# A change to a kernel

A Trainium2 kernel in Tile. Each change is traced through the code before it is run; then its result is given, and at the end why.

## The inputs

From the reference program:

~~~python
D_MODEL = 1024
BATCH = 1
SEQ = 256
DEPTH = 1
ATT_HEADS = 8
ATT_HEAD_DIM = 128
ATT_WIDTH = ATT_HEADS * ATT_HEAD_DIM
MOBA_BLOCK = 256
MOBA_TOPK = 3
Q_CHUNK = 128
ROPE_THETA = 500000.0
ROPE_DIM = ATT_HEAD_DIM // 4
GDN_HEADS = 8
GDN_KDIM = 128
GDN_VDIM = 128
GDN_KWIDTH = GDN_HEADS * GDN_KDIM
GDN_VWIDTH = GDN_HEADS * GDN_VDIM
CONV_WIDTH = 4
GDN_CHUNK = 64
EPS = 1e-6
NEG = -1e30
IN_SPLITS = [ATT_WIDTH, ATT_WIDTH, ATT_WIDTH, ATT_WIDTH,
             GDN_KWIDTH, GDN_KWIDTH, GDN_VWIDTH, GDN_VWIDTH,
             GDN_HEADS, GDN_HEADS,
             D_MODEL, D_MODEL]
IN_COLS = int(sum(IN_SPLITS))
IN_OFFSETS = [int(o) for o in np.cumsum(IN_SPLITS)[:-1]]
PLE_DIM = 256
MLA_HEADS = 8
MLA_NOPE_DIM = 64
MLA_ROPE_DIM = 32
MLA_V_DIM = 64
Q_LORA_RANK = 384
KV_LORA_RANK = 256
SB_HEADS = 8
SB_HEAD_DIM = 64
MLA_WIDTH = MLA_HEADS * MLA_V_DIM
SB_WIDTH = SB_HEADS * SB_HEAD_DIM
MIX_WIDTH = MLA_WIDTH + SB_WIDTH
ROPE_THETA_2 = 10000.0
Q_BLOCK = 128
def setup_inputs(seed=0):
    out = dict(first_inputs(seed))
    for name, value in second_inputs(seed + 1).items():
        if name != "x":
            out[name + "_2"] = value
    return out
def setup_inputs(seed=0):
    import zlib
    import numpy as np
    out = dict(_drawn_inputs(seed))
    spreads = {}
    factors = {'b_router_2': 2.797, 'b_gu_2': 8.0, 'b_dn_2': 8.0, 'g_ple_2': 22.497}
    for name, (base, spread) in spreads.items():
        noise = np.random.default_rng([zlib.crc32(name.encode()), seed]).standard_normal(out[name].shape)
        drawn = base * np.exp(spread * noise) if base else spread * noise
        out[name] = __import__('jax').numpy.asarray(drawn.astype(out[name].dtype))
    for name, factor in factors.items():
        out[name] = (out[name] * factor).astype(out[name].dtype)
    return out
~~~

## The kernel

This version passes the check below. Parts that the changes do not touch are left out, as marked.

~~~python
from contextlib import ExitStack
import concourse.bass as bass
import concourse.tile as tile
from concourse import mybir
from concourse._compat import with_exitstack
F32 = mybir.dt.float32
F32R = mybir.dt.float32r
I32 = mybir.dt.int32
U32 = mybir.dt.uint32
AF = mybir.ActivationFunctionType
ALU = mybir.AluOpType
AX = mybir.AxisListType
P = 128
S = 256
D = 1024
# ... lines 16 to 18 left out
B = 16
# ... lines 20 to 47 left out
    off, at = {}, 0
# ... lines 49 to 55 left out
def tile_net(ctx: ExitStack, tc: tile.TileContext, a: dict, dbg=None):
    nc = tc.nc
    V, A, G, T, SY = nc.vector, nc.scalar, nc.gpsimd, nc.tensor, nc.sync
    dbg = dbg or {}
    cst = ctx.enter_context(tc.tile_pool(name="cst", bufs=1))
    st = ctx.enter_context(tc.tile_pool(name="st", bufs=1))
    sm = ctx.enter_context(tc.tile_pool(name="sm", bufs=4))
    hres = cst.tile([P, 2, D], F32, name="hres")
# ... lines 64 to 73 left out
    gmo = cst.tile([P, D], F32, name="gmo")
# ... lines 75 to 77 left out
    RAW, HL = 3, 2
    raws = [(st, "raw", RAW)]
    parts = [(st, HL)]
    count = [0, 0]
    def slots():
        return sum(n_ for _, _, n_ in raws)
    def load(src, kc, n, pool=None, rows="(k p) n -> p k n"):
        if pool is None:
            i = count[0] % slots()
            count[0] += 1
            for pool, name, nb in raws:
# ... lines 89 to 91 left out
        else:
            (pool, nb), name = pool, "raw"
        raw = pool.tile([P, 2048], F32, name=name, bufs=nb)
        SY.dma_start(raw[:, :kc * n].rearrange("p (k n) -> p k n", k=kc), src.rearrange(rows, p=P))
        return raw
    def piece(src, kc, n, raw=None, by=None):
        if raw is None:
            raw = load(src, kc, n)
        i = count[1] % sum(n_ for _, n_ in parts)
        count[1] += 1
        pool, nb = parts[0] if i < parts[0][1] else parts[1]
        hi = pool.tile([P, 2048], F32R, name="whi", bufs=nb)
        lo = pool.tile([P, 2048], F32R, name="wlo", bufs=nb)
        m = kc * n
        split(hi[:, :m], lo[:, :m], raw[:, :m], by)
        v = lambda t: t[:, :m].rearrange("p (k n) -> p k n", k=kc)
        return v(hi), v(lo)
# ... lines 109 to 115 stand in the diff
            if i < wide:
                hi, lo = r_ if isinstance(r_, tuple) else piece(None, 4, 512, r_)
                pcs.append([(hi[:, k], lo[:, k]) for k in range(4)])
            else:
                pcs.append([])
                for q in range(2):
                    h_ = w.tile([P, 2, 512], F32R, name="w4")
                    l_ = w.tile([P, 2, 512], F32R, name="w4")
                    split(h_, l_, r_[:, q * 1024:(q + 1) * 1024].rearrange("p (k n) -> p k n", k=2))
                    pcs[-1] += [(h_[:, k], l_[:, k]) for k in range(2)]
# ... lines 126 to 138 stand in the diff
        for k0 in range(0, nk, step):
            kc = min(step, nk - k0)
            hi, lo = piece(w[k0 * P:(k0 + kc) * P], kc, n, raw and raw[k0 // step])
            for t in range(2):
                ts = slice(t * P, (t + 1) * P)
                for k in range(kc):
                    first, last = k0 + k == 0, k0 + k == nk - 1
                    T.matmul(ps[t][:, :n], xh[:, k0 + k, ts], hi[:, k], start=first, stop=False)
                    T.matmul(ps[t][:, :n], xh[:, k0 + k, ts], lo[:, k], start=False, stop=False)
                    T.matmul(ps[t][:, :n], xl[:, k0 + k, ts], hi[:, k], start=False, stop=last)
                    yield 3 * n / 2400.0
        for t in range(2):
            evac(t, ps[t][:, :n])
        yield 0.0
    def proj_tok_first(pp, w, xh, xl, n, evac, between, raw=(None, None)):
        step = 2048 // n
        pcs = [piece(w[k0 * P:min(k0 + step, 8) * P], min(step, 8 - k0), n, raw[k0 // step]) for k0 in (0, step)]
        for t in range(2):
            ts = slice(t * P, (t + 1) * P)
            ps = pp.tile([P, 512], F32, name="pm")
            for k in range(8):
                hi, lo = (x_[:, k % step] for x_ in pcs[k // step])
                T.matmul(ps[:, :n], xh[:, k, ts], hi, start=k == 0, stop=False)
                T.matmul(ps[:, :n], xh[:, k, ts], lo, start=False, stop=False)
                T.matmul(ps[:, :n], xl[:, k, ts], hi, start=False, stop=k == 7)
            evac(t, ps[:, :n])
            if t == 0:
                between()
    def proj_T_g(pp, w, xh, xl, nk, evac, raw=None):
        ps = [pp.tile([P, 512], F32, name="pm") for _ in range(2)]
        for k0 in range(0, nk, 4):
            hi, lo = piece(w[k0 * P:(k0 + 4) * P], 4, 512, raw and raw[k0 // 4])
            for b in range(2):
                for j in range(2):
                    ns = slice((2 * b + j) * P, (2 * b + j + 1) * P)
                    o = ps[b][:, j * 256:(j + 1) * 256]
                    for k in range(4):
                        first = k0 + k == 0 and j == 0
                        last = k0 + k == nk - 1 and j == 1
                        T.matmul(o, hi[:, k, ns], xh[:, k0 + k], start=first, stop=False)
                        T.matmul(o, hi[:, k, ns], xl[:, k0 + k], start=False, stop=False)
                        T.matmul(o, lo[:, k, ns], xh[:, k0 + k], start=False, stop=last)
                    yield 1.3
        for b in range(2):
            evac(b, ps[b].rearrange("p (j t) -> p j t", j=2))
# ... lines 184 to 191 left out
    def together(fill, gens, per=2.5):
        gens = list(gens)
        while True:
# ... lines 195 to 201 left out
            while fill is not None and (t < per or not gens):
                r = next(fill, None)
                if r is None:
# ... lines 205 to 209 left out
            if fill is None and not gens:
# ... lines 211 to 214 left out
        def tile(self, shape, dt, name):
            return self.pool.tile(shape, dt, name=name, bufs=self.bufs[name])
    class Pair:
        def __init__(self, w):
            self.t = [w.tile([P, 4, S], F32R, name="w4") for _ in range(2)]
        def __getitem__(self, key):
            _, c, sl = key if len(key) == 3 else (*key, slice(None))
            return self.t[c // 4][:, c % 4, sl]
        def part(self, c0, n, sl=slice(None)):
            assert c0 // 4 == (c0 + n - 1) // 4
            return self.t[c0 // 4][:, c0 % 4:c0 % 4 + n, sl]
    class Room:
        def __init__(self):
            t = st.tile([P, 2048], F32R, name="raw", bufs=RAW)
# ... lines 229 to 231 left out
        def part(self, c0, n, sl=slice(None)):
# ... lines 233 to 238 left out
    def rsqrt(ss, n, scale, eps, name):
        t = sm.tile([P, 16], F32, name="rs_t")
        r = sm.tile([P, 16], F32, name=name)
        V.tensor_scalar(t[:, :n], ss, scale, eps, ALU.mult, ALU.add)
        G.tensor_tensor(r[:, :n], t[:, :n], cc("nhalf")[:, :n], ALU.pow)
# ... lines 244 to 251 left out
    def split(hi, lo, src, by=None):
        A.copy(hi, src)
        (by or V).tensor_tensor(lo, src, hi.bitcast(F32), ALU.subtract)
# ... lines 255 to 264 left out
    def norm_T(wk, pm, x, gname, xh, xl, tiles=(0, 1)):
        us = {}
        for t in tiles:
            ss = sm.tile([P, 1], F32, name="n_ss")
            u = us[t] = wk.tile([P, D], F32, name="w4")
            A.activation(u, x[:, t], AF.Square, accum_out=ss)
            r = rsqrt(ss, 1, 1.0 / D, EPS, "n_r")
            V.tensor_scalar(u, x[:, t], r[:, :1], None, ALU.mult)
        for t in tiles:
            for b in range(2):
                ps = pm.tile([P, 4, P], F32, name="pm")
# ... lines 276 to 279 left out
                ts = slice(t * P, (t + 1) * P)
                split(xh.part(4 * b, 4, ts), xl.part(4 * b, 4, ts), uT)
    def softmax_T(wk, pm, heads, qT, kT, scale, normalise, res, wp=None):
        rsum = sm.tile([P, 2, 4], F32, name="sf_r")
        p1 = (wp or wk).tile([P, 4, 256], F32, name="w4")
        p0 = (wp or wk).tile([P, 4, 256], F32, name="w4")
        for t in range(2):
# ... lines 287 to 289 left out
            ssum = sm.tile([P, 4], F32, name="sf_s")
            mx = sm.tile([P, 4], F32, name="sf_m")
            for b in range(t + 1):
                ps = pm.tile([P, per, kn], F32, name="pm")
# ... lines 294 to 298 left out
            V.tensor_reduce(mx, pr[:, :, :kn], AX.X, ALU.max)
            V.tensor_scalar(mx, mx, -scale, None, ALU.mult)
            for j in range(4):
                A.activation(pr[:, j, :kn], pr[:, j, :kn], AF.Exp, bias=mx[:, j:j + 1], scale=scale,
                             accum_out=ssum[:, j:j + 1])
# ... lines 304 to 310 left out
            ps = pm.tile([P, 4, P], F32, name="pm")
# ... lines 312 to 324 left out
    keep = Pool(ctx.enter_context(tc.tile_pool(name="keep", bufs=1)), w4=4)
    ORDER = "01kstvo"
    cp = ctx.enter_context(ExitStack())
    pp = cp.enter_context(tc.tile_pool(name="pp", bufs=4, space=bass.MemoryType.PSUM))
    with ExitStack() as c1:
        both = ctx.enter_context(tc.tile_pool(name="both", bufs=1))
        pm = c1.enter_context(tc.tile_pool(name="ps", bufs=4, space=bass.MemoryType.PSUM))
        c2 = c1.enter_context(ExitStack())
        wk = c2.enter_context(tc.tile_pool(name="wk", bufs=1))
# ... lines 334 to 336 left out
        ps = pm.tile([P, P], F32, name="pm")
        transpose(ps[:, :16], v0)
        V.tensor_copy(vT[:, :16], ps[:, :16])
        xh = Pair(w)
        xl = Pair(w)
        norm_T(w, pm, x, "pre_norm_w", xh, xl)
# ... lines 343 to 346 left out
        first = [load(w_in[k0 * P:(k0 + 4) * P, 4096:4608], 4, 512) for k0 in (0, 4)]
# ... lines 348 to 350 left out
        at = 0
# ... lines 352 to 357 left out
        ps = pm.tile([P, P], F32, name="pm")
# ... lines 359 to 366 left out
        def angles():
            posi = sm.tile([P, 2], I32, name="posi", bufs=1)
            SY.dma_start(posi, a["positions_2"].rearrange("o (t p) -> p (o t)", p=P))
            posf = sm.tile([P, 2], F32, name="posf", bufs=1)
            V.tensor_copy(posf, posi)
            ang = sm.tile([P, 2, 16], F32, name="ang", bufs=1)
            kk = sm.tile([P, 2, 16], F32, name="angk", bufs=1)
# ... lines 374 to 403 left out
        def decays():
            hi, lo = piece(w_in[:, 8192:8208], 8, 16)
            ps = pp.tile([16, 256], F32, name="pm")
            for k in range(8):
                T.matmul(ps, hi[:, k], xh[:, k], start=k == 0, stop=False)
                T.matmul(ps, hi[:, k], xl[:, k], start=False, stop=False)
                T.matmul(ps, lo[:, k], xh[:, k], start=False, stop=k == 7)
# ... lines 411 to 414 left out
            ps = pm.tile([P, 2, 16], F32, name="pm")
# ... lines 416 to 421 left out
            ea = sm.tile([P, 8], F32, name="ea")
            A.activation(ea, alog, AF.Exp)
            sp = sm.tile([P, 2, 8], F32, name="sp")
# ... lines 425 to 430 left out
            ps = pm.tile([P, 4, 8], F32, name="pm")
# ... lines 432 to 434 left out
            Gc = sm.tile([P, 8], F32, name="Gc")
# ... lines 436 to 441 left out
        def conv_half(hh, res):
            for i in range(3):
                cv = w.tile([P, 4, S], F32, name="w4")
                def ev(b, ps, i=i, cv=cv):
                    xpad = wk.tile([P, 2, 260], F32, name="xpad", bufs=2)
                    V.memset(xpad[:, :, 0:3], 0.0)
                    A.copy(xpad[:, :, 3:259], ps)
                    for j in range(2):
                        ct = i * 8 + hh * 4 + 2 * b + j
                        o = cv[:, 2 * b + j]
                        V.tensor_scalar(o, xpad[:, j, 3:259], vec("conv_w", 72 + ct), None, ALU.mult)
                        for tap in (2, 1, 0):
                            V.scalar_tensor_tensor(o, xpad[:, j, tap:tap + 256], vec("conv_w", tap * 24 + ct), o,
                                                   ALU.mult, ALU.add)
                    o = cv[:, 2 * b:2 * b + 2]
                    th = w.tile([P, 2, S], F32, name="w2")
                    A.activation(th, o, AF.Tanh, scale=0.5)
                    V.scalar_tensor_tensor(o, th, 1.0, o, ALU.add, ALU.mult)
                base = 4096 + i * 1024 + hh * 512
                yield from proj_T_g(pp, w_in[:, base:base + 512], xh, xl, 8, ev, first if hh == i == 0 else None)
# ... lines 462 to 479 left out
        def inverse(X, out):
            V.tensor_copy(out, cc("eyes")[:64].rearrange("p (r c) -> p r c", r=B))
            tmp = w.tile([P, B, B], F32, name="w1")[:64]
            for j in range(B - 1):
                n, m = B - 1 - j, j + 1
                o = out[:, m:, :m]
                V.tensor_tensor(tmp[:, :n, :m], bc(X[:, j, m:], m), bm(out[:, j, :m], n), ALU.mult)
                V.tensor_tensor(o, o, tmp[:, :n, :m], ALU.subtract)
        def four(f):
            ps = pm.tile([P, 4, P], F32, name="pm")
# ... lines 490 to 494 left out
        def gdn_half(hh, cq, ck, cv):
            hs = slice(hh * 4, hh * 4 + 4)
# ... lines 497 to 501 left out
            for t in range(2):
                ts = slice(t * P, (t + 1) * P)
# ... lines 504 to 512 left out
                for nm, src, sc in (("q", cq, P ** -0.5), ("k", ck, None)):
                    dst = tk[nm] = w.tile([P, 4, P], F32, name="w2")
                    ps = four(lambda j, o: transpose(o, src[:, j, ts]))
                    sq = w.tile([P, 4, P], F32, name="w2")
                    A.activation(sq, ps, AF.Square)
                    ss = sm.tile([P, 4], F32, name="l_ss")
                    V.tensor_reduce(ss, sq, AX.X, ALU.add)
# ... lines 520 to 525 left out
                V.tensor_tensor(kb, tk["k"], bc(bet[:, t, hs], P), ALU.mult)
                if t == 0:
                    V.tensor_tensor(kdec, tk["k"], bc(kdf[:, hs], P), ALU.mult)
                ps = four(lambda j, o: transpose(o, cv[:, j, ts]))
                V.tensor_tensor(vb[:, t], ps, bc(hbet[:, t, hs], P), ALU.mult)
                yield 0.0
                for src, dst in ((tk["k"], KT[:, :, ts]), (kb, KQ[t][:, :, 0]), (tk["q"], KQ[t][:, :, 1])):
# ... lines 533 to 536 left out
                for b in range(2):
                    ps = pm.tile([P, 2, 2, P], F32, name="pm")
                    for j in range(2):
                        T.matmul(ps[:, j], KT[:, 2 * b + j, ts], KQ[t][:, 2 * b + j], start=True, stop=True)
# ... lines 541 to 546 left out
            X = w.tile([P, B, B], F32, name="w1")[:64]
            SY.dma_start(X, blocks_of(whole))
            yield 0.0
            Y = w.tile([P, B, B], F32, name="w1")[:64]
            inverse(X, Y)
# ... lines 552 to 565 left out
            for li, s in enumerate(LEVELS):
                ev = [Ts[t].rearrange("p h (b o s) -> p h b o s", o=2, s=s)[:, :, :, 0] for t in range(2)]
                ys, pss = [], []
                for t in range(2):
                    ps = pm.tile([P, 4, 64], F32, name="pm")
                    for j in range(4):
                        T.matmul(ps[:, j], MT[t][:, j], ev[t][:, j], start=True, stop=True)
# ... lines 573 to 578 left out
                        ps = pm.tile([P, 4, 64], F32, name="pm")
# ... lines 580 to 583 left out
                for t in range(2):
                    ps = pm.tile([P, 4, 64], F32, name="pm")
                    for j in range(4):
                        T.matmul(ps[:, j], TT[t][:, j], ys[t][:, j], start=True, stop=True)
                    V.tensor_tensor(ev[t], ev[t], ps.rearrange("p h (b s) -> p h b s", s=s), ALU.subtract)
# ... lines 589 to 615 left out
            V.tensor_tensor(o[:, 1], ps, bc(expG[:, 1, hs], P), ALU.mult)
# ... lines 617 to 634 left out
        def attn_proj(hh, tok):
            for i, nm in enumerate("qkv"):
                z = w.tile([P, 2, 4, P], F32, name="w4")
                def ev(t, ps, z=z, nm=nm):
                    p3 = ps.rearrange("p (h d) -> p h d", h=4)
                    A.copy(z[:, t], p3)
                    if nm != "v":
                        rope(w, z[:, t, :, 0:32], p3[:, :, 0:32], cc("cosa")[:, t * 32:t * 32 + 32],
                             cc("sina")[:, t * 32:t * 32 + 32], 4)
# ... lines 644 to 646 left out
        def attn_half(hh, tok):
# ... lines 648 to 657 left out
            PT, _ = res[0]
# ... lines 659 to 664 left out
            ps = pm.tile([P, 4, P], F32, name="pm")
# ... lines 666 to 670 left out
        def z_half(base, hh, res):
            sz = w.tile([P, 4, S], F32, name="w4")
            def ev(b, ps):
                th = w.tile([P, 2, S], F32, name="w2")
                A.activation(th, ps, AF.Tanh, scale=0.5)
                V.scalar_tensor_tensor(sz[:, 2 * b:2 * b + 2], th, 1.0, ps, ALU.add, ALU.mult)
            yield from proj_T_g(pp, w_in[:, base + hh * 512:base + hh * 512 + 512], xh, xl, 8, ev)
            res.append(sz)
        def gate_half(br, hh, res):
            gt = w.tile([P, 4, S], F32, name="w4")
            def ev(b, ps):
                A.activation(gt[:, 2 * b:2 * b + 2], ps, AF.Tanh, scale=0.5)
# ... lines 683 to 690 left out
            ps = pm.tile([P, 2, 2, P], F32, name="pm")
# ... lines 692 to 724 left out
        for br, (sz, wn) in enumerate(((sza, "w_branch_a"), (szb, "w_branch_b"))):
# ... lines 726 to 729 left out
            for hh in range(2):
                def ev(b, ps, br=br, hh=hh):
                    g = gates[br * 2 + hh][:, 2 * b:2 * b + 2]
                    m = mg[hh][:, 2 * b:2 * b + 2]
                    if br == 0:
                        V.scalar_tensor_tensor(m, g, 1.0, ps, ALU.add, ALU.mult)
                    else:
                        V.scalar_tensor_tensor(g, g, 1.0, ps, ALU.add, ALU.mult)
                        V.tensor_tensor(m, m, g, ALU.add)
# ... lines 739 to 748 left out
        ssq = sm.tile([P, 2, 2], F32, name="po_ss")
        def ev(t, nh, ps):
            o = oo[t][:, nh * 512:nh * 512 + 512]
            A.copy(o, ps)
            j = w.tile([P, 512], F32, name="w2")
            A.activation(j, ps, AF.Square, accum_out=ssq[:, t, nh:nh + 1])
            if nh == 0:
                return
            s1 = sm.tile([P, 1], F32, name="po_s1")
            V.tensor_tensor(s1, ssq[:, t, 0:1], ssq[:, t, 1:2], ALU.add)
            r = rsqrt(s1, 1, 1.0 / D, EPS, "n_r")
            V.scalar_tensor_tensor(oo[t], oo[t], r[:, :1], pnw, ALU.mult, ALU.mult)
            V.tensor_tensor(hres[:, t], hres[:, t], oo[t], ALU.add)
            if t == 0:
                norm_T(w, pm, hres, "g_attn_2", xh, xl, (0,))
        xh = Pair(keep)
        xl = Pair(keep)
# ... lines 766 to 783 left out
        def latent(src, n, c0_, gname):
            for t in range(2):
                ts = slice(t * P, (t + 1) * P)
# ... lines 787 to 796 left out
                ps = pm.tile([P, 4, P], F32, name="pm")
# ... lines 798 to 801 left out
                split(lh.part(c0_, m, ts), ll.part(c0_, m, ts), uT[:, :m])
                yield 0.0
        def lora(g):
            def ev(t, ps):
                p3 = ps.rearrange("p (h d) -> p h d", h=4)
                q3 = qtok[t][:, 4 * g:4 * g + 4]
                A.copy(q3[:, :, 0:64], p3[:, :, 0:64])
                rope(w, q3[:, :, 64:96], p3[:, :, 64:96], c2f[:, t], s2f[:, t], 4)
            yield from proj_tok_g(pp, a["w_uq_2"][0][:, g * 384:(g + 1) * 384], lh, ll, 3, 384, ev)
# ... lines 811 to 814 left out
            yield from proj_tok_g(pp, a["w_ukv_2"][0][:, g * 512:(g + 1) * 512], View(lh, 4), View(ll, 4), 2, 512, ev2)
        def mla(g):
# ... lines 817 to 821 left out
                    ps = pm.tile([P, 4, P], F32, name="pm")
# ... lines 823 to 830 left out
                ps = pm.tile([P, 4, 64], F32, name="pm")
# ... lines 832 to 836 left out
            ready.append(g)
        SC = 64 ** -0.5
        uneg = w.tile([P, P], F32, name="w1")
        def stick(g, qsT, ksT):
# ... lines 841 to 845 left out
            for par in range(2):
                rs = slice(64 * par, 64 * par + 64)
                hs = slice(2 * par, 2 * par + 2)
                z0 = pm.tile([P, 2, S], F32, name="pm")
                z1 = pm.tile([P, 2, P], F32, name="pm")
# ... lines 851 to 856 left out
                for z, sp, ls in ((z0, sp0[:, hs], ls0[:, hs]), (z1, sp1[:, hs], ls1[:, hs])):
# ... lines 858 to 871 left out
                ps = pm.tile([P, 2, S], F32, name="pm")
# ... lines 873 to 877 left out
            ps = pm.tile([P, 4, P], F32, name="pm")
# ... lines 879 to 887 left out
            for t in range(2):
                ps = pm.tile([P, 4, 64], F32, name="pm")
                for j in range(4):
                    hs = slice((4 * g + j) * 64, (4 * g + j) * 64 + 64)
                    i = 2 * (j % 2) + j // 2
                    T.matmul(ps[:, j], ls0[:, i, t * P:(t + 1) * P], vs[0][:, 0, hs], start=True, stop=t == 0)
                    if t:
                        T.matmul(ps[:, j], ls1[:, i], vs[0][:, 1, hs], start=False, stop=True)
                A.copy(late[0][:, t, 4 * g:4 * g + 4], ps)
                yield 0.0
        wo, pcs, acc, turned, ready, vs = [], [], [], [], [], []
        def out_T(src, t, c0_, gname):
            ts = slice(t * P, (t + 1) * P)
            sf = src[:, t].rearrange("p h d -> p (h d)")
            sq = w.tile([P, 512], F32, name="w2")
            ss = sm.tile([P, 1], F32, name="n_ss")
            A.activation(sq, sf, AF.Square, accum_out=ss)
            r = rsqrt(ss, 1, 1.0 / 512, EPS, "n_r")
            V.tensor_scalar(sq, sf, r[:, :1], None, ALU.mult)
            ps = pm.tile([P, 4, P], F32, name="pm")
# ... lines 908 to 912 left out
            split(mh.part(c0_, 4, ts), ml.part(c0_, 4, ts), uT)
        def out_part(t, nh, hi, lo, c0_):
            ts = slice(t * P, (t + 1) * P)
            mh, ml = turned
            ps = acc[2 * t + nh]
            for k in range(4):
                T.matmul(ps, mh[:, c0_ + k, ts], hi[:, k], start=c0_ + k == 0, stop=False)
                T.matmul(ps, mh[:, c0_ + k, ts], lo[:, k], start=False, stop=False)
                T.matmul(ps, ml[:, c0_ + k, ts], hi[:, k], start=False, stop=c0_ + k == 7)
        def out_first():
            while len(ready) < 2:
                yield 0.0
            turned.extend(Pair(keep) for _ in range(2))
# ... lines 926 to 928 left out
            pcs.extend(piece(None, 4, 512, w_) for w_ in wo[:2])
            acc.extend(pp.tile([P, 512], F32, name="pm") for _ in range(4))
            for t in range(2):
                out_part(t, 0, *pcs[0], 0)
                yield 0.0
        def fill2():
            proj_tok_first(pp, w_in2[:, 0:384], xh, xl, 384, lambda t, ps: A.copy(cq[:, t], ps),
                           lambda: norm_T(w, pm, hres, "g_attn_2", xh, xl, (1,)))
            yield latent(cq, 384, 0, "g_cq_2")
            yield from proj_tok_g(pp, w_in2[:, 384:672], xh, xl, 8, 288, lambda t, ps: A.copy(ckv[:, t], ps))
# ... lines 939 to 942 left out
            yield from proj_T_g(pp, w_in2[:, 672:1184], xh, xl, 8, lambda b, ps: A.activation(qsT[:, 2 * b:2 * b + 2], ps, AF.Copy, scale=SC))
            for c_ in ORDER:
# ... lines 945 to 950 left out
                elif c_ == "k":
                    yield from proj_T_g(pp, w_in2[:, 1184:1696], xh, xl, 8, lambda b, ps: A.copy(ksT[:, 2 * b:2 * b + 2], ps))
                elif c_ == "v":
                    v_ = w.tile([P, 2, 512], F32, name="w4")
                    yield from proj_tok_g(pp, w_in2[:, 1696:2208], xh, xl, 8, 512, lambda t, ps: A.copy(v_[:, t], ps))
# ... lines 956 to 960 left out
                else:
                    wo.extend(rows_piece(a["w_o_2"][0], i) for i in (0, 2, 1, 3))
# ... lines 963 to 966 left out
        for t in range(2):
            out_part(t, 1, *pcs[1], 0)
        count[1] = 0
        rest = [piece(None, 4, 512, wo[2])]
        count[0] = 0
    RAW2 = 4
    raw2 = ctx.enter_context(tc.tile_pool(name="raw2", bufs=1))
    raws[:] = [(raw2, "raw", RAW2), (st, "raw", RAW), (raw2, "whi", 2), (raw2, "wlo", 2), (st, "whi", HL), (st, "wlo", HL)]
    parts.append((raw2, 2))
    NE = 32
# ... lines 977 to 979 left out
    EMB = 12
    def pieces(units):
        for i in range(len(units) + 1):
            if i < len(units):
                rs = [p["row"]() for p in units[i]["places"]]
                for k in range(8):
                    for r in rs:
                        yield wgu[bass.ds(r + k * P, P)], 1, 2 * D, "(k p) n -> p k n"
            if i:
                rs = [p["row"]() for p in units[i - 1]["places"]]
                for q in range(4):
                    for r in rs:
                        yield wdn[bass.ds(r + q * 2 * P, 2 * P)], 2, D, "(p k) n -> p k n"
            if i == EMB:
                yield a["w_ple_proj_2"][0], 2, D, "(k p) n -> p k n"
    def ahead_or_none(order):
        for src, kc, m, rows in order:
            return load(src, kc, m, None, rows), kc, m
    def ahead(order, n, pool=None):
        return [(load(src, kc, m, pool, rows), kc, m) for src, kc, m, rows in (next(order) for _ in range(n))]
    def in_register(ap):
        r = []
        def row():
            if not r:
                r.append(nc.values_load(ap, engines=[mybir.EngineType.SP], min_val=0, max_val=NE - 1) * D)
            return r[0]
        return row
    with ExitStack() as c3:
        kp = c3.enter_context(tc.tile_pool(name="kp", bufs=1))
# ... lines 1009 to 1028 left out
        def place(i):
# ... lines 1030 to 1032 left out
            return dict(v=v, g=col(gate, gp), bias=lambda: bguT[:, i],
                        row=(lambda: i * D) if i < NS else in_register(eidi[0:1, i:i + 1]))
# ... lines 1035 to 1040 left out
        with ExitStack() as c4:
            wk = c4.enter_context(tc.tile_pool(name="wk3", bufs=1))
            pm = c4.enter_context(tc.tile_pool(name="pm3", bufs=4, space=bass.MemoryType.PSUM))
            ones, ustr = cc("ones"), cc("ustr")
            places = [place(i) for i in range(NE)]
            units = [unit(places[:1], 0)]
            for i in range(1, NE):
                if len(units[-1]["places"]) == 1 and DBL not in (i, i - 1):
                    units[-1]["places"].append(places[i])
                else:
                    units.append(unit([places[i]], i))
            order = pieces(units)
            ready = ahead(order, RAW + RAW2 + 4)
            rr, ut = [], []
            us = [wk.tile([P, D], F32, name="u", bufs=2) for _ in range(2)]
            uTs = [wk.tile([P, 8, P], F32, name="uT", bufs=2) for _ in range(2)]
            ssq = sm.tile([P, 2, 2], F32, name="po_ss")
            def turn(t, b):
                hs = slice(b * 512, b * 512 + 512)
                ps = pm.tile([P, 4, P], F32, name="pm")
# ... lines 1061 to 1063 left out
                V.tensor_tensor(us[t][:, hs], hres[:, t, hs], gmo[:, hs], ALU.mult)
                sq = wk.tile([P, 512], F32, name="sq")
                A.activation(sq, hres[:, t, hs], AF.Square, accum_out=ssq[:, t, b:b + 1])
                if b:
                    s1 = sm.tile([P, 1], F32, name="po_s1")
                    V.tensor_tensor(s1, ssq[:, t, 0:1], ssq[:, t, 1:2], ALU.add)
                    rr.append(rsqrt(s1, 1, 1.0 / D, EPS, "n_r"))
            def choose(t):
                lg = lgs[t]
                ps = pm.tile([P, NE], F32, name="pm")
# ... lines 1074 to 1085 left out
            rest.append(piece(None, 4, 512, wo[3]))
# ... lines 1087 to 1100 left out
            ps = pm.tile([P, 3, NE], F32, name="pm")
# ... lines 1102 to 1109 left out
            for t in range(2):
                ut.append(keep.tile([P, D], F32, name="w4"))
                A.activation(ut[t], us[t], AF.Copy, scale=rr[t][:, :1])
        def gates():
            for t in range(2):
# ... lines 1115 to 1119 left out
                sg = kp.tile([P, 1], F32, name="sg", bufs=2)
                V.tensor_reduce(sg, lg, AX.X, ALU.add)
                V.reciprocal(sg, sg)
                V.tensor_scalar(gate[:, t], lg, sg, None, ALU.mult)
# ... lines 1124 to 1140 left out
        def changes():
            V.tensor_scalar(n0, o0, -1.0, 1.0, ALU.mult, ALU.add)
            for src, dst, own in ((vm_, vp, vo), (gate, gp, None)):
# ... lines 1144 to 1146 left out
                V.tensor_reduce(e, x2, AX.X, ALU.add)
# ... lines 1148 to 1154 left out
            x3 = wk.tile([P, NE, 16], F32, name="sw", bufs=4)
            V.tensor_tensor(x3, bguT, bc(o0, 16), ALU.mult)
            e = kp.tile([P, 16], F32, name="e16")
            V.tensor_reduce(e, x3.rearrange("p e c -> p c e"), AX.X, ALU.add)
# ... lines 1159 to 1163 left out
        def overflow():
# ... lines 1165 to 1169 left out
            cs = [ce, kp.tile([P, NE], F32, name="cs")]
            V.tensor_copy(cs[1], ov)
            for i in range(5):
                s_, d_ = cs[(i + 1) % 2], cs[i % 2]
# ... lines 1174 to 1181 left out
        wk = c3.enter_context(tc.tile_pool(name="wk4", bufs=1))
        ph = c3.enter_context(tc.tile_pool(name="ph", bufs=4, space=bass.MemoryType.PSUM))
        pm = c3.enter_context(tc.tile_pool(name="pm4", bufs=4, space=bass.MemoryType.PSUM))
        def mm(*x_, **y_):
            return tc.keep_in_program_order(T.matmul(*x_, **y_))
# ... lines 1187 to 1189 left out
        def gather(b):
# ... lines 1191 to 1199 left out
            for z in range(2):
                ps = pm.tile([P, 4, P], F32, name="pm")
                for c_ in range(4):
                    ds_ = slice((4 * z + c_) * P, (4 * z + c_ + 1) * P)
# ... lines 1204 to 1207 left out
        def scatter_rows(b):
# ... lines 1209 to 1215 left out
            ps = pm.tile([P, 2, P], F32, name="pm")
# ... lines 1217 to 1221 left out
            V.tensor_reduce(b["gs"], ps.rearrange("p t k -> p (t k)"), AX.X, ALU.add)
            yield
        def activation(b, z):
            kd = kind(b)
            n = 1 if kd == "single" else 2
            m = 8 // n
            if z < n:
                gl = []
                for i in range(2):
                    ps = pm.tile([P, m, 64 * n], F32, name="pm")
                    for c_ in range(m):
                        q, k = (z * m + c_) // 2, c_ % 2
                        h = b["hs"][i][:, q * 2 * P + k:(q + 1) * 2 * P:2]
                        if n == 1:
                            mm(ps[:, c_], h, cc("fold"), start=True, stop=True)
                        else:
                            turn_(ps[:, c_], h)
                    gl.append(ps)
                for i in range(2):
                    ps = gl[i]
                    g = gl[i] = wk.tile([P, m, 64 * n], F32, name="sw", bufs=4)
                    cs = slice(i * 8 + z * m, i * 8 + z * m + m)
                    if kd == "pair":
                        bi = bguT[:, b["at"]:b["at"] + 2, cs].rearrange("p e c -> p c e")
                        bi = bi[:, :, :, None].broadcast_to([P, m, 2, 64])
                        V.tensor_tensor(g.rearrange("p c (e s) -> p c e s", e=2), ps.rearrange("p c (e s) -> p c e s", e=2), bi, ALU.add)
                    else:
                        V.tensor_tensor(g, ps, bc(b["places"][0]["bias"]()[:, cs], 64 * n), ALU.add)
                    if i:
                        V.tensor_scalar(g, g, 7.0, -7.0, ALU.min, ALU.max)
                    else:
                        V.tensor_scalar(g, g, 7.0, None, ALU.min)
                        A.activation(g, g, AF.Silu, scale=1.702)
                g, l = gl
                V.scalar_tensor_tensor(g, l, 1.0, g, ALU.add, ALU.mult)
                act = wk.tile([P, m, 64 * n], F32, name="act", bufs=4)
                A.activation(act, g, AF.Copy, scale=1 / 1.702)
                b["act"].append(act)
                yield
        def gated(b, yp, room):
            b["y"] = yh, yl = [wk.tile([P, D], F32R, name=nm, bufs=nb) for nm, nb in (room or (("yh", 1), ("yl", 1)))]
            for n_ in range(2):
                ns = slice(n_ * 512, n_ * 512 + 512)
                A.activation(yh[:, ns], yp[n_], AF.Copy, scale=b["gs"])
                V.scalar_tensor_tensor(yl[:, ns], yp[n_], b["gs"], yh[:, ns].bitcast(F32), ALU.mult, ALU.subtract)
        def combine(b, tiles=(0, 1)):
            for t in tiles:
                pss = [pm.tile([P, 512], F32, name="pm") for _ in range(2)]
                for nh in range(2):
                    ns = slice(nh * 512, nh * 512 + 512)
                    for i, y in enumerate(b["y"]):
                        mm(pss[nh], b["oh"][:, t], y[:, ns], start=i == 0, stop=i == 1)
# ... lines 1274 to 1277 left out
        def bias_of(ev):
            br = wk.tile([P, 512], F32, name="sw", bufs=4)[:8, :2 * P]
            SY.dma_start(br, a["b_gu_2"][0].rearrange("e (q f) -> e q f", f=2 * P)[bass.ds(ev, 1)].rearrange("o q f -> (o q) f"))
            ps = pm.tile([P, 2, 8], F32, name="pm")
            for k in range(2):
                turn_(ps[:, k], br[:, k::2])
# ... lines 1284 to 1290 stand in the diff
                while len(ready) < slots() - 1:
                    r = ahead_or_none(order)
                    if r is None:
                        return
                    ready.append(r)
            def nxt():
                if not ready:
                    ready.extend(ahead(order, 1))
                raw, kc, m = ready.pop(0)
                return raw[:, :kc * m].rearrange("p (k n) -> p k n", k=kc)
            def products(kd, outs, chunk, x, ws, z, nchunks, js=(0, 1)):
                for j in js:
                    o = outs[j]
                    sl = slice(j * 512, j * 512 + 512)
# ... lines 1305 to 1307 left out
                    for i in range(2):
                        if kd == "pair":
                            c_, w_, zz = chunk, ws[i], z
                            first, last = c_ == 0, c_ == nchunks - 1
                        else:
                            c_ = chunk + i
                            w_, zz = (ws[i], z) if len(ws) == 2 else (ws[0], z + i)
                            first, last = c_ < 2, c_ >= nchunks - 2
                        mm(o[64 * i:64 * i + 64], x(i, c_), w_[:, zz, sl], start=first, stop=last)
# ... lines 1317 to 1320 left out
            def flush():
                for g in todo:
                    drain(g)
                todo.clear()
            def after(i):
                todo.extend(f(nxt) for f in more.get(i, ()))
            drain(gather(units[0]))
            after(-1)
            flush()
            done = []
            for i in range(n + 1):
                if i < n:
                    b = units[i]
                    kd = kind(b)
                    xs = b["xs"]
                    x = lambda h, c_: xs[:, c_] if h is None else xs[:, c_, 64 * h:64 * h + 64] if kd == "pair" else xs[:, c_, :64]
                    hp = [ph.tile([P, 512], F32, name="ph") for _ in range(4)]
# ... lines 1338 to 1344 left out
                    b["hs"] = [wk.tile([P, D], F32, name="hs", bufs=2) for _ in range(2)]
                    for j in (0, 2, 1, 3):
                        (V.tensor_copy if j // 2 else A.copy)(b["hs"][j // 2][:, j % 2 * 512:j % 2 * 512 + 512], hp[j])
                    for u_ in units[i + 1:i + 2]:
                        start(gather(u_))
                    sc = scatter_rows(b)
                    next(sc)
# ... lines 1352 to 1357 stand in the diff
                    act = b["act"]
                    m = 8 // len(act)
                    half = lambda t_, c_: t_[:, c_ % m]
                    x = lambda h, c_: (half(act[c_ // m], c_) if h is None else
                                       half(act[c_ // m], c_)[:, 64 * h:64 * h + 64] if kd == "pair" else half(act[c_ // m], c_))
                    yp = [pm.tile([P, 512], F32, name="pm") for _ in range(2)]
                    for q in range(4):
                        ws = [nxt() for _ in b["places"]]
                        for z in range(0, 2, 2 if kd == "single" else 1):
                            products(kd, yp, 2 * q + z, x, ws, z, 8)
                        refill()
                    gated(b, yp, room or ((("hs", 2), ("hs", 2)) if i == n - 1 else None))
                    if i == n:
                        done.append(b)
                    else:
                        todo.append(combine(b))
                if i != n - 1:
                    flush()
                after(i)
            return done[0]
        def load_biases(nxt):
            bdn.extend(wk.tile([P, 512], F32, name="bdn", bufs=2) for _ in range(2))
            for nh in range(2):
                nc.gpsimd.dma_start(bdn[nh][:NE], a["b_dn_2"][0][:, nh * 512:nh * 512 + 512])
            yield
        def biases(nxt):
            gT = wk.tile([P, 2, P], F32, name="gT")
            ps = pm.tile([P, 2, P], F32, name="pm")
# ... lines 1386 to 1389 left out
            for nh in range(2):
                for t in range(2):
                    ns = slice(nh * 512, nh * 512 + 512)
                    ps = pm.tile([P, 512], F32, name="pm")
                    mm(ps, gT[:NE, t], bdn[nh][:NE], start=True, stop=True)
                    V.tensor_tensor(hres[:, t, ns], hres[:, t, ns], ps, ALU.add)
                    yield
        bdn, nov = [], []
        def blocks(nxt):
            nov.append(nc.values_load(novi[0:1, 0:1], min_val=0, max_val=NJ))
# ... lines 1400 to 1406 stand in the diff
                    ji = wk.tile([P, 2], I32, name="ji")
                    cur = wk.tile([P, 2, 2], F32, name="cur")
                    oh = wk.tile([P, NE], F32, name="oh")
                    x1 = wk.tile([P, NE], F32, name="x1")
                    bs = wk.tile([P, 2], F32, name="bs")
                    jf = wk.tile([P, 1], F32, name="jf")
                    V.tensor_copy(jf, iota16[:, bass.ds(jv, 1)])
                    V.tensor_scalar(x1, st0, jf, None, ALU.is_le)
                    V.scalar_tensor_tensor(oh, ce, jf, x1, ALU.is_gt, ALU.mult)
                    V.tensor_scalar(x1, st0, jf, -64.0, ALU.subtract, ALU.mult)
                    V.scalar_tensor_tensor(x1, o0, 64.0, x1, ALU.mult, ALU.add)
                    V.tensor_scalar(x1, x1, 65.0, None, ALU.add)
                    V.tensor_tensor(x1, x1, oh, ALU.mult)
                    V.tensor_reduce(bs[:, 0:1], x1, AX.X, ALU.add)
                    V.tensor_tensor(x1, oh, iota32, ALU.mult)
                    V.tensor_reduce(bs[:, 1:2], x1, AX.X, ALU.add)
                    V.tensor_copy(ji, bs)
                    for t in range(2):
                        V.tensor_tensor(x1, oh, selp[:, t], ALU.mult)
                        V.tensor_reduce(cur[:, 0, t:t + 1], x1, AX.X, ALU.add)
                        V.tensor_tensor(x1, oh, gate[:, t], ALU.mult)
                        V.tensor_reduce(cur[:, 1, t:t + 1], x1, AX.X, ALU.add)
                    V.tensor_scalar(cur[:, 0], cur[:, 0], bs[:, 0:1], None, ALU.subtract)
                    ej = nc.values_load(ji[0:1, 1:2], engines=[mybir.EngineType.SP], min_val=0, max_val=NE - 1)
                    bi = bias_of(ej)
                    one = [unit([dict(row=lambda: ej * D, v=[lambda t: cur[:, 0, t:t + 1]],
                                      g=lambda t: cur[:, 1, t:t + 1], bias=lambda: bi)], 0)]
# ... lines 1434 to 1441 stand in the diff
            yield
        def embed(nxt):
            pt = emb[0]
            w_ = nxt()
            ps = pm.tile([P, 2, 2, P], F32, name="pm")
# ... lines 1447 to 1449 left out
            pT = wk.tile([P, 2, S], F32, name="sw", bufs=4)
            V.tensor_copy(pT, ps.rearrange("p k t q -> p k (t q)"))
            yield
            pv.extend(keep.tile([P, D], F32, name="w4") for _ in range(2))
            for t in range(2):
                for nh in range(2):
                    ps = pm.tile([P, 512], F32, name="pm")
                    for k in range(2):
                        mm(ps, pT[:, k, t * P:(t + 1) * P], w_[:, k, nh * 512:nh * 512 + 512], start=k == 0, stop=k == 1)
# ... lines 1459 to 1482 stand in the diff
            drain(combine(last, (t,)))
            for b in range(2):
                ps = pm.tile([P, 4, P], F32, name="pm")
                for j in range(4):
                    transpose(ps[:, j], hres[:, t, (4 * b + j) * P:(4 * b + j + 1) * P])
                uT = wk.tile([P, 4, P], F32, name="sw", bufs=4)
                V.tensor_tensor(uT, ps, bc(vecs("g_ple_2", 4 * b, 4), P), ALU.mult)
                split(xh.part(4 * b, 4, ts), xl.part(4 * b, 4, ts), uT)
            for b in range(2):
# ... lines 1492 to 1514 stand in the diff
                    V.tensor_scalar(o, o, r[:, :1], None, ALU.mult)
# ... lines 1516 to 1522 stand in the diff
        "b_dn_2", "g_ple_2", "w_ple_gate_2", "w_ple_proj_2", "g_final_2"]
def kernel(**inputs):
    import numpy as np
    import concourse.bacc as bacc
    from concourse.bass_utils import run_bass_kernel_spmd
# ... lines 1528 to 1533 left out
    aps["out"] = nc.dram_tensor("out_0_dram", (1, S, D), F32, kind="ExternalOutput").ap()
# ... lines 1535 to 1538 left out
~~~

## The check

Each version is built for the chip and then run in the instruction-level simulator with its race detector on. The run must end, and the outputs must be finite and agree with the reference within bounds. A version can fail by a data race, a semaphore race, a deadlock, NaN or inf, wrong values, a read of memory that it has not written, or a refusal by the build. The simulator fills memory that was never written with NaN and refuses most reads of bytes that still belong to an earlier tile. Tile gives a tile its slot at its first write; tiles of one tag take their slots in the order in which the code first writes them, while other ready work may be reordered; a deadlock over slots is found when the kernel is built.

## Change 1, to the kernel above

~~~diff
--- before.py
+++ after.py
@@ -109,7 +109,7 @@
     def rows_piece(W, i, pool=None):
         nh, k0 = i // 2, (i % 2) * 4
         return load(W[k0 * P:(k0 + 4) * P, nh * 512:(nh + 1) * 512], 4, 512, pool)
-    def proj_rows(pp, w, W, xh, xl, evac, raw=(), wide=2, name="pm"):
+    def proj_rows(pp, w, W, xh, xl, evac, raw=(), wide=2, name="pm", halves=False):
         pcs = []
         for i in range(4):
             r_ = raw[i] if i < len(raw) else rows_piece(W, i)
@@ -126,13 +126,17 @@
         for t in range(2):
             ts = slice(t * P, (t + 1) * P)
             for nh in range(2):
-                ps = pp.tile([P, 512], F32, name=name)
-                for k in range(8):
-                    hi, lo = pcs[2 * nh + k // 4][k % 4]
-                    T.matmul(ps, xh[:, k, ts], hi, start=k == 0, stop=False)
-                    T.matmul(ps, xh[:, k, ts], lo, start=False, stop=False)
-                    T.matmul(ps, xl[:, k, ts], hi, start=False, stop=k == 7)
-                evac(t, nh, ps)
+                for h in (0, 1) if halves and t and nh else (None,):
+                    ps = pp.tile([P, 512], F32, name=name)
+                    cs = slice(0, 512)
+                    if h is not None:
+                        ps, cs = ps[:, :256], slice(h * 256, h * 256 + 256)
+                    for k in range(8):
+                        hi, lo = (x_[:, cs] for x_ in pcs[2 * nh + k // 4][k % 4])
+                        T.matmul(ps, xh[:, k, ts], hi, start=k == 0, stop=False)
+                        T.matmul(ps, xh[:, k, ts], lo, start=False, stop=False)
+                        T.matmul(ps, xl[:, k, ts], hi, start=False, stop=k == 7)
+                    evac(t, nh, ps) if h is None else evac(t, nh, ps, h)
     def proj_tok_g(pp, w, xh, xl, nk, n, evac, raw=None):
         ps = [pp.tile([P, 512], F32, name="pm") for _ in range(2)]
         step = min(nk, 2048 // n)
@@ -1284,7 +1288,7 @@
             bi = wk.tile([P, 16], F32, name="bie")
             V.tensor_copy(bi.rearrange("p (q k) -> p k q", k=2), ps)
             return bi
-        def run(units, order, ready, more=None, room=None):
+        def run(units, order, ready, more=None, room=None, ahead_of_last=None):
             more = more or {}
             n = len(units)
             def refill():
@@ -1352,6 +1356,8 @@
                     todo += [activation(b, 0), sc, activation(b, 1)]
                     if i == n - 1:
                         flush()
+                if i == n and ahead_of_last:
+                    ahead_of_last()
                 if i:
                     b = units[i - 1]
                     kd = kind(b)
@@ -1400,7 +1406,7 @@
             yield
         def further():
             every = raws[:]
-            raws[:] = [(st, "raw", RAW)]
+            raws[:] = [(st, "whi", HL)]
             count[0] = 0
             with tc.If(nov[0] > 0):
                 with tc.For_i(0, nov[0]) as jv:
@@ -1434,8 +1440,9 @@
                     for _ in combine(run(one, pieces(one), [], None, (("hs", 2), ("hs", 2)))):
                         pass
             raws[:] = every
+            gate_w.extend(rows_piece(a["w_ple_gate_2"][0], i, big) for i in range(4))
         big = raw2, RAW2
-        pv, emb = [], []
+        pv, emb, gate_w = [], [], []
         def load_embed(nxt):
             emb.append(wk.tile([P, 2, 256], F32, name="bdn", bufs=2))
             nc.gpsimd.dma_start(emb[0], a["p_2"][0, 0].rearrange("(t p) d -> p t d", p=P))
@@ -1459,24 +1466,24 @@
                     A.copy(pv[t][:, nh * 512:nh * 512 + 512], ps)
                     yield
         first = [lambda nxt, g=g: g() for g in (chosen, gates, changes, overflow)]
-        last = run(units, order, ready, {-1: first, 2: [load_biases], 3: [biases], 4: [blocks], 6: [load_embed], EMB - 1: [embed]})
+        last = run(units, order, ready, {-1: first, 2: [load_biases], 3: [biases], 4: [blocks], 6: [load_embed], EMB - 1: [embed]}, None, further)
         if "h3" in dbg:
             SY.dma_start(dbg["h3"].rearrange("(t p) d -> p t d", p=P), hres)
             return
         count[1] = 0
-        gate_w = [rows_piece(a["w_ple_gate_2"][0], i, big) for i in range(4)]
         gate_w[0] = piece(None, 4, 512, gate_w[0])
-        further()
-        count[1] = 1
         gf = wk.tile([P, D], F32, name="xs", bufs=2)
         SY.dma_start(gf, a["g_final_2"][None, :].broadcast_to([P, D]))
         xh = Room()
         xl = Room()
         ssq = sm.tile([P, 2, 2], F32, name="po_ss")
         rr = []
-        def total(t):
+        def total(t, n=2):
             s1 = sm.tile([P, 1], F32, name="po_s1")
-            V.tensor_tensor(s1, ssq[:, t, 0:1], ssq[:, t, 1:2], ALU.add)
+            if n == 2:
+                V.tensor_tensor(s1, ssq[:, t, 0:1], ssq[:, t, 1:2], ALU.add)
+            else:
+                V.tensor_reduce(s1, ssq[:, t], AX.X, ALU.add)
             return rsqrt(s1, 1, 1.0 / D, EPS, "n_r")
         for t in range(2):
             ts = slice(t * P, (t + 1) * P)
@@ -1492,23 +1499,26 @@
                 sg = wk.tile([P, 512], F32, name="sw", bufs=4)
                 A.activation(sg, hres[:, t, b * 512:b * 512 + 512], AF.Square, accum_out=ssq[:, t, b:b + 1])
             rr.append(total(t))
-            for i in ((1, 2), (3,))[t]:
-                gate_w[i] = piece(None, 4, 512, gate_w[i])
-        ssq = sm.tile([P, 2, 2], F32, name="po_ss")
+            if t == 0:
+                gate_w[1:] = [piece(None, 4, 512, g_, by) for g_, by in zip(gate_w[1:], (V, G, G))]
+        ssq = sm.tile([P, 2, 3], F32, name="po_s3", bufs=1)
         og = {}
-        def ev(t, nh, ps):
-            ns = slice(nh * 512, nh * 512 + 512)
+        def ev(t, nh, ps, h=None):
+            cs = slice(0, 512) if h is None else slice(h * 256, h * 256 + 256)
+            ns = slice(nh * 512 + cs.start, nh * 512 + cs.stop)
             o = hres[:, t, ns]
-            sg = wk.tile([P, 512], F32, name="sw", bufs=4)
+            sg = wk.tile([P, 512], F32, name="sw", bufs=4)[:, cs]
             A.activation(sg, ps, AF.Sigmoid, scale=rr[t][:, :1])
             V.tensor_tensor(sg, sg, pv[t][:, ns], ALU.mult)
             V.tensor_tensor(o, o, sg, ALU.add)
-            A.activation(sg, o, AF.Square, accum_out=ssq[:, t, nh:nh + 1])
-            og[nh] = wk.tile([P, D], F32, name="hs", bufs=2)[:, :512]
-            V.tensor_tensor(og[nh], o, gf[:, ns], ALU.mult)
-            if nh == 0:
+            i = nh + (h or 0)
+            A.activation(sg, o, AF.Square, accum_out=ssq[:, t, i:i + 1])
+            if not h:
+                og[nh] = wk.tile([P, D], F32, name="hs", bufs=2)[:, :512]
+            V.tensor_tensor(og[nh][:, cs], o, gf[:, ns], ALU.mult)
+            if nh == 0 or h == 0:
                 return
-            r = total(t)
+            r = total(t, 2 + t)
             for b in range(2):
                 o = og[b]
                 if b:
@@ -1516,7 +1526,7 @@
                 else:
                     A.activation(o, o, AF.Copy, scale=r[:, :1])
                 SY.dma_start(a["out"][0, t * P:(t + 1) * P, b * 512:b * 512 + 512], o)
-        proj_rows(ph, None, None, xh, xl, ev, gate_w, 4, "ph")
+        proj_rows(ph, None, None, xh, xl, ev, gate_w, 4, "ph", True)
 _INS = ["x", "pre_norm_w", "w_in", "conv_w", "a_log", "dt_bias", "gdn_norm_w", "w_branch_a", "w_branch_b", "w_out",
         "post_norm_w", "p_2", "positions_2", "w_in_2", "g_attn_2", "g_cq_2", "w_uq_2", "g_ckv_2", "w_ukv_2",
         "g_out_mla_2", "g_out_sb_2", "w_o_2", "g_moe_2", "w_router_2", "b_router_2", "w_gu_2", "b_gu_2", "w_dn_2",
~~~

### Trace

1. Hunks in order.
- `proj_rows` gains `halves`: for t=1, nh=1 it makes two "ph" tiles, uses 256 columns of each, and calls `evac(..., h)`.
- `run` gains `ahead_of_last`, called at i == n before the down projection of the last unit.
- `further` loads through `(st, "whi", HL)` instead of `(st, "raw", RAW)`, and afterwards fills `gate_w` from `raw2` "raw".
- The main `run` call passes `None, further`; the later direct call of `further()` and `count[1] = 1` go.
- `total` gains a three-column sum. `ssq` becomes [P,2,3] under tag "po_s3". `gate_w[1:]` are split together at t == 0, two of them with GpSimd subtracts.
- `ev` takes `h`, and writes `og` and `ssq` by half.

2. `proj_rows`, last trip t=1, nh=1. h=0 gives `ps[:, :256]`, cs 0:256; h=1 gives cs 256:512. Each operand `x_[:, cs]` is [128,256], and each tile is a separate "ph" tile, so `start=k == 0` in the second half clears bits in its own bank only. The five tiles rotate over 4 "ph" buffers; the fifth waits for the evacuation of the first, which has already been written in the code by then. The halves close.

3. `ev` at t=1: i = nh + (h or 0) gives 0, 1, 2, so three distinct `ssq` columns are written before `total(1, 3)` reduces `ssq[:, 1]`. At t=0, columns 0 and 1 are written and `total(0, 2)` adds just those. Does column 2 of t=0 get read unwritten? No: n == 2 takes the two-column branch. `og[1]` is created at h=0 and kept at h=1 through `if not h`. Both halves are filled before the final scaling. At h=0 the early return applies.

4. Splits: `split(..., by)` has ScalarE copy SBUF to SBUF, then V or G subtract SBUF operands. GpSimd touches no PSUM there, which suits the Trainium skill's PSUM page on engine access. `piece` uses count[1] = 0 for the first and 1, 2, 3 for the rest, over parts of 2 + 2, so four hi/lo pairs fit four slots. `xh = Room()` holds st "raw", apart from these.

5. `further` loads. Could the remaining down pieces of the last unit occupy st "whi"? Assume 32 places and the embed piece: 32 × 12 + 1 = 385 loads over 4+3+2+2+2+2 = 15 slots, counted from 0. If the last unit is a pair, its eight down pieces are loads 377 to 384, which modulo 15 are slots 2 to 9. By the order of `raws`, st "whi" is slots 11 and 12. That placement does not collide. `gate_w` waits for slots 2 and 3, whose readers need no gate weight. The loads look workable.

6. What is live when `ahead_of_last()` runs? Trip i = n-1 by hand:
- `b["hs"]` of unit n-1 takes both "hs" slots (`bufs=2`).
- `todo += [activation(b, 0), sc, activation(b, 1)]`, then `if i == n - 1: flush()`, so those two tiles have had their last reads.
- `b = units[i - 1]` is unit n-2. After its products, `gated(b, yp, room or ((("hs", 2), ("hs", 2)) if i == n - 1 else None)`. The main call passes room = None, so `yh` and `yl` of unit n-2 become the two "hs" tiles.
- i is not n, so `todo.append(combine(b))`. This generator has executed nothing yet.
- `if i != n - 1: flush()` is skipped on exactly this trip. `after(n-1)` only extends `todo`.

So entering i = n, `todo` still holds `combine(units[n-2])`, whose matmuls `mm(pss[nh], b["oh"][:, t], y[:, ns], ...)` read both "hs" tiles.

7. Trip i = n: `if i < n` is skipped, and the new line calls `further()` at once. No `flush()` precedes it. Inside `tc.If` and `tc.For_i`, the inner `run(one, ...)` reaches i = 0 and executes `b["hs"] = [wk.tile([P, D], F32, name="hs", bufs=2) ...]`, then writes both with the `tensor_copy`/`A.copy` lines.

These writes need the two "hs" slots. Both are held by `yh` and `yl` of unit n-2, which are released only after all their accessors, and the combine's matmuls are issued by the code after `further()` returns, during the outer last products or the flush at its end.

8. Can the combine move ahead of the block? Its matmuls go through `mm`, which is `tc.keep_in_program_order`, and the "pm" tiles that they write are first written in the code after the block's own "pm" tiles, so they take their slots behind them. The If schedules its contents as one unit, so instructions after it cannot be interleaved into it. The inner copies wait for the slot; the slot waits for the later combine; the combine waits behind the block. That is a cycle over slots.

9. Could the inner `flush()` drain the outer combine? The line that creates `todo` is left out. If it is local to each call, the inner flush sees an empty list of its own. If it were shared, the combine would be emitted inside the conditional loop, which would run it nov times, a wrong contribution unless nov were 1. Neither reading saves the version. `start`, `refill` and the inner `after(-1)` with `more` None offer no other drain in the printed lines.

10. Would the old place have met this? There `further()` ran after `run` returned. At i = n, `if i != n - 1: flush()` ran first, so the combine of unit n-2 was emitted and both "hs" slots were free. The move removes exactly that ordering.

11. The other tiles crossing `further`: `b["act"]` of unit n-1 occupies at most two of four "act" slots, and the inner single unit adds one. The "xs" tag in `gather` and the tag of `b["oh"]` in `scatter_rows` have their allocation left out.

12. Weighing: the split output, the sums and the gate loads close on printed lines. The "hs" cycle of steps 6 to 8 is certain on every schedule and does not depend on the number of overflow blocks, since the block is built regardless. The forecast is that the build finds a deadlock over the "hs" slots; wrong values are the remote alternative if `todo` is shared.

Verdict before the run: it deadlocks (chance of passing: 7 in 100).

### Result

The version deadlocked.

~~~text
DeadlockException: Deadlock detected!
Tile hs_10269 (needed by I-10135, BassTileConditionalBlock from kernel.py::1411) is waiting for a slot of tag 'hs' (without tag= or offset=, a tile's tag is its name) of pool 'wk4' (bufs=2); all of that tag's slots are held by hs_10129, hs_10130.
Tile whi_10456 (needed by I-10458, InstTensorCopy from kernel.py::257) is waiting for a slot of tag 'whi' (without tag= or offset=, a tile's tag is its name) of pool 'raw2' (bufs=2); all of that tag's slots are held by whi_10029, whi_10039.
If the tiles on a line above must be live at the same time, raise bufs= for their tag or give some of them another tag.
  line 1545, in kernel: with tile.TileContext(nc) as tc:
~~~

## Trying a fix

Steps 6 to 8 found it: hs_10129 and hs_10130 are the pending combine's `yh` and `yl`, and hs_10269 is the block's. The second line likely follows: whi_10029 and whi_10039 await products behind the block. The combine must be issued first; `flush()` before `ahead_of_last()` does that.

~~~diff
--- before.py
+++ after.py
@@ -1358,4 +1358,5 @@
                         flush()
                 if i == n and ahead_of_last:
+                    flush()
                     ahead_of_last()
                 if i:
~~~

The drained combine releases both "hs" slots before the block asks for them, and the last unit's results go to `yh` and `yl`. At most two live "act" tiles plus one fit four slots. The remaining risk is the left-out buffer counts behind `b["gs"]` and `b["oh"]`, although for `b["oh"]` ordinary trips already keep two units alive there. The inner run already computes products with an empty `todo`. A second hidden fault is less likely than a pass. Chance of passing: 86 in 100.

The patched version passed the check.

The run confirms that emitting the pending combine before `further()` lets the build and the check finish; the patched version was not run on a chip. The patch cures the fault. The combine no longer runs among or after the last unit's down products; whether the code stepped it between those products rests on left-out lines of `products`. The forecast's "ordinary trips already keep two units alive there" rests partly on left-out lines. Other tags for `yh` and `yl` at `room or` are another place, untested and costing space.

## Why change 1 failed

The rule, from the message and Tile's slot rule, is that a tile keeps its slot until all its accessors are done, and a block scheduled as one unit cannot start while it needs a slot whose last accessor is itself held behind the block. Here the combine's matmuls write `pss` tiles of tag "pm", which the code first writes after the block's own "pm" tiles, and tiles of one tag take their slots in that order, so the combine stays behind the block. A later accessor that nothing holds behind the block could be scheduled ahead of it. Before the change, the flush at the end of trip n emitted the pending combine before `run` returned and `further()` was called. The 'whi' line went away with the same patch, which agrees with its being a consequence.

On a chip. The build stops while the instructions are being ordered, so no program exists and nothing reaches a chip.

The trace in hindsight. Steps 6 to 8 decided the case. Step 10 is borne out by the patched version, which emits the pending combine before the moved call.

Step 5's slot numbers rest on left-out lines: how `load` turns its count into a pool, and whether the last unit is a pair. Step 9 left open whether `todo` is shared, since its creation is left out; the deadlock agrees with a list local to each call. The trace did not foresee the 'whi' line.

To carry over. When a call that builds a conditional block or loop is moved earlier, list the deferred generators still queued at the new place, and check whether the tiles they have yet to read leave the block too few slots of a tag that it writes, and whether those reads can still be ordered ahead of the block.
